# A change to a kernel

A Trainium2 kernel in Tile. Each change is traced through the code before it is run; then its result is given, and at the end why.

## The inputs

From the reference program:

~~~python
D_MODEL = 1024
BATCH = 1
SEQ = 512
DEPTH = 2
GRID_W = 64
CTX_LEN = 256
HEAD_DIM = 64
NA_HEADS = 8
NA_WIDTH = NA_HEADS * HEAD_DIM
WIN_R = 8
WIN_C = 16
GQA_Q_HEADS = 8
GQA_KV_HEADS = 2
GQA_GROUP = GQA_Q_HEADS // GQA_KV_HEADS
GQA_WIDTH = GQA_Q_HEADS * HEAD_DIM
GQA_KV_WIDTH = GQA_KV_HEADS * HEAD_DIM
Q_BLOCK = 128
ROPE_THETA = 10000.0
ROT_AXIS = HEAD_DIM // 2
EPS = 1e-6
SPLIT_SIZES = (NA_WIDTH, NA_WIDTH, GQA_KV_WIDTH, GQA_KV_WIDTH,
               NA_WIDTH, GQA_WIDTH, NA_WIDTH, GQA_WIDTH, D_MODEL, D_MODEL)
KV_COLS = 2 * NA_WIDTH + 2 * GQA_KV_WIDTH
IN_COLS = sum(SPLIT_SIZES)
NORM_EPS = 1e-6
CONV_K = 4
ATTN_HEADS = 8
ATTN_HEAD_DIM = 64
ATTN_WIDTH = ATTN_HEADS * ATTN_HEAD_DIM
DILATED_PATTERNS = ((128, 1), (512, 4), (2048, 16))
ATTN_BLOCK = 128
LRU_WIDTH = D_MODEL // 2
LRU_BLOCKS = 8
LRU_C = 8.0
AB_IN = 3 * ATTN_WIDTH + 2 * LRU_WIDTH
DN_HEADS = 8
DN_HEAD_DIM = 128
DN_WIDTH = DN_HEADS * DN_HEAD_DIM
DN_CHUNK = 64
XA_HEADS = 4
N_MEM = 256
def setup_inputs(seed=0):
    out = dict(first_inputs(seed))
    for name, value in second_inputs(seed + 1).items():
        if name != "x":
            out[name + "_2"] = value
    return out
def setup_inputs(seed=0):
    import zlib
    import numpy as np
    out = dict(_drawn_inputs(seed))
    spreads = {}
    factors = {'norm_g': 2.904,
     'q_norm_a': 8.0,
     'k_norm_a': 8.0,
     'q_norm_b': 8.0,
     'k_norm_b': 8.0,
     'rpb': 8.0,
     'ffn1_norm_2': 4.397,
     'mix_norm_2': 2.752,
     'xa_norm_2': 8.0,
     'xa_mem_norm_2': 8.0,
     'ffn2_norm_2': 5.421,
     'lru_b_a_2': 8.0,
     'lru_b_x_2': 8.0,
     'dn_o_norm_2': 5.628,
     'final_norm_2': 2.786}
    for name, (base, spread) in spreads.items():
        noise = np.random.default_rng([zlib.crc32(name.encode()), seed]).standard_normal(out[name].shape)
        drawn = base * np.exp(spread * noise) if base else spread * noise
        out[name] = __import__('jax').numpy.asarray(drawn.astype(out[name].dtype))
    for name, factor in factors.items():
        out[name] = (out[name] * factor).astype(out[name].dtype)
    return out
~~~

## The kernel

This version passes the check below. Parts that the changes do not touch are left out, as marked.

~~~python
# ... lines 1 to 4 stand in the diff
from concourse._compat import with_exitstack
F32 = mybir.dt.float32
F32R = mybir.dt.float32r
I32 = mybir.dt.int32
AF = mybir.ActivationFunctionType
OP = mybir.AluOpType
AX = mybir.AxisListType
P = 128
# ... lines 13 to 15 left out
L = 256
T = S + L
NT = 6
DEPTH = 2
# ... lines 20 to 26 left out
_CST = {}
_off = 0
for _n, _w in (("ident", 128), ("perm", 128), ("triu", 128), ("incl", 128),
               ("ones", 128), ("sel", 2)):
    _CST[_n] = (_off, _off + _w)
    _off += _w
CST_W = _off
# ... lines 34 to 48 left out
class Net:
    def __init__(self, ctx, tc, I):
        self.ctx, self.tc, self.nc, self.I = ctx, tc, tc.nc, I
        self.cp = ctx.enter_context(tc.tile_pool(name="cp", bufs=1))
        self.sm = ctx.enter_context(tc.tile_pool(name="sm", bufs=3))
        self.wst = ctx.enter_context(tc.tile_pool(name="wst", bufs=3))
# ... lines 55 to 79 stand in the diff
        self.perm = perm
        cols = self.cp.tile([P, COL_W], F32, name="cols", tag="cols")
        nc.sync.dma_start(cols, I["cols"])
        self.col = {n: cols[:, a:b] for n, (a, b) in _COL.items()}
    def bcast_row(self, ap, n, name, pool=None):
        t = (pool or self.cp).tile([P, n], F32, name=name, tag=name)
# ... lines 86 to 92 left out
        s = self.wst.tile([P, 1024], F32, name="ws", tag="ws")[:, :n]
        self.nc.sync.dma_start(s, src)
        h = self.whi.tile([P, 1024], F32R, name="wh", tag="wh")[:, :n]
# ... lines 96 to 98 left out
    def mm3(self, pt, items, first=True, last=True):
        mm, n = self.nc.tensor.matmul, len(items)
        for i, (sh, sl, mh, ml) in enumerate(items):
            mm(pt, sh, mh, start=first and i == 0, stop=False)
            mm(pt, sh, ml, start=False, stop=False)
            mm(pt, sl, mh, start=False, stop=last and i == n - 1)
    def small(self, shape, name, dt=F32, bufs=3):
        return self.sm.tile(shape, dt, name=name, tag=name, bufs=bufs)
    def rsqrt(self, src, n, mul, add, bufs=3):
# ... lines 108 to 116 left out
        for _ in range(3):
# ... lines 118 to 122 left out
        ps = self.psum()
# ... lines 124 to 137 left out
class Start:
    def __init__(self, net):
        self.net = net
        nc, sm = net.nc, net.sm
        self.mod = [net.cp.tile([P, 24, 2], F32, name=f"mod{l}", tag=f"mod{l}") for l in range(DEPTH)]
        self.A = [net.cp.tile([P, 8, 2], F32, name=f"modA{l}", tag=f"modA{l}") for l in range(DEPTH)]
        self.gate = [net.cp.tile([P, 8, 2], F32, name=f"modG{l}", tag=f"modG{l}") for l in range(DEPTH)]
        self.kd = [net.dram([P, 8 * L], f"xak{l}") for l in range(DEPTH)]
        self.vd = [net.dram([P, 2 * D], f"xav{l}") for l in range(DEPTH)]
    def silu_c(self):
        net, nc = self.net, self.net.nc
# ... lines 149 to 151 left out
        self.sT = net.cp.tile([P, 8, 4], F32R, name="sT", tag="sT")
        nc.scalar.activation(self.sT[:, :, 0:2], s, AF.Copy)
        nc.vector.tensor_tensor(self.sT[:, :, 2:4], s, self.sT[:, :, 0:2].bitcast(F32), op=OP.subtract)
    def ada(self, l, pool):
        net, nc = self.net, self.net.nc
        steps = []
# ... lines 158 to 166 stand in the diff
                    nc.tensor.matmul(st["ps"][:4, :], self.sT[:, 2 * q + k, :], w[:, k, :],
                                     start=(q == 0 and k == 0 and i == 0), stop=(q == 3 and k == 1 and i == 1))
            if q == 3:
                y = pool.tile([4, 512], F32, name="yada", tag="yada", bufs=2)
                nc.scalar.activation(y, st["ps"][:4, :], AF.Copy)
                for j in range(4):
                    at = (4 * g + j) * 2
                    nc.tensor.matmul(st["mod"][:, at:at + 2], y[:, j * P:(j + 1) * P], net.c["sel"][:4, :],
                                     start=True, stop=True)
            if g == 5 and q == 3:
                mod = self.mod[l]
                b = net.col["b_ada"][:, 24 * l:24 * l + 24]
                nc.vector.tensor_tensor(mod, st["mod"][:, :48].rearrange("p (a b) -> p a b", b=2),
                                        b.unsqueeze(2).to_broadcast([P, 24, 2]), op=OP.add)
                g_ = net.col["norm_g"][:, 8 * l:8 * l + 8]
                nc.vector.scalar_tensor_tensor(self.A[l], mod[:, 8:16, :], 1.0,
                                               g_.unsqueeze(2).to_broadcast([P, 8, 2]), op0=OP.add, op1=OP.mult)
                nc.vector.tensor_scalar(self.gate[l], mod[:, 16:24, :], 0.5, None, op0=OP.mult)
# ... lines 185 to 188 left out
    def memory(self, pool):
        net, nc = self.net, self.net.nc
        self.mem = pool.tile([P, 8, L], F32, name="memT", tag="memT", bufs=1)
        nc.sync.dma_start(self.mem, net.I["memT"].rearrange("(c p) t -> p c t", p=P))
        acc = pool.tile([P, L], F32, name="macc", tag="macc", bufs=1)
        for c in range(8):
            sq = acc if c == 0 else pool.tile([P, L], F32, name="msq", tag="msq", bufs=2)
# ... lines 196 to 202 stand in the diff
        nc.vector.tensor_copy(r, net.rsqrt(ps[:, :2], 2, 1.0 / D, EPS))
        self.mr = r
        self.mrb = pool.tile([P, L], F32, name="mrb", tag="mrb", bufs=1)
        net.rows(r, range(2), self.mrb)
    def kv(self, l, pool):
        net, nc = self.net, self.net.nc
        steps = []
        st = {}
        def prep():
            mh = pool.tile([P, 8, L], F32R, name="mh", tag="mh", bufs=1)
            ml = pool.tile([P, 8, L], F32R, name="ml", tag="ml", bufs=1)
# ... lines 214 to 220 left out
        def kpiece(j):
            if j == 0:
# ... lines 223 to 229 stand in the diff
            nc.sync.dma_start(self.kd[l][:, j * L:(j + 1) * L], o)
        def vpiece(g, q):
# ... lines 232 to 238 stand in the diff
                if q == 3:
# ... lines 240 to 248 left out
class Block1:
    def __init__(self, net, start, ctx):
        self.net, self.start = net, start
        self.hp = ctx.enter_context(net.tc.tile_pool(name="hx", bufs=8))
# ... lines 253 to 265 left out
        net, nc = self.net, self.net.nc
        n = xs[0].shape[1]
        nt = n // P
        ps = net.psum()
# ... lines 270 to 276 left out
    def modulated(self, xs, l, i):
        net, nc = self.net, self.net.nc
        A, B = self.start.A[l], self.start.mod[l]
# ... lines 280 to 298 left out
    def head_norm(self, ps, nh, out):
        net, nc = self.net, self.net.nc
        n = nh * HD
        sq = self.bp.tile([P, 256], F32, name="hsq", tag="hsq")[:, :n]
# ... lines 303 to 308 left out
    def rope(self, x, nh, t, tabs, out):
# ... lines 310 to 313 left out
        sw = self.bp.tile([P, 256], F32, name="rsw", tag="rsw", bufs=1)[:, :nh * HD]
# ... lines 315 to 320 left out
    def stacked(self, src, nt, name):
        net, nc = self.net, self.net.nc
        hl = self.bp.tile([P, NT, P], F32R, name="hl", tag="hl")[:, :nt, :]
        nc.scalar.activation(hl[:, :, 0:HD], src, AF.Copy)
        nc.vector.tensor_tensor(hl[:, :, HD:P], src, hl[:, :, 0:HD].bitcast(F32), op=OP.subtract)
        out = self.bp.tile([P, T], F32R, name=name, tag=name)[:, :nt * P]
# ... lines 327 to 333 left out
    def swapped(self, a, name):
        net, nc = self.net, self.net.nc
        out = self.bp.tile([P, T], F32R, name=name, tag=name)
# ... lines 337 to 345 left out
    def weighted(self, po, p, parts, n0=0):
        net, nc = self.net, self.net.nc
        parts = sorted(parts, key=lambda a: a[0] - a[1])
        for g0 in range(0, len(parts), 4):
            g = parts[g0:g0 + 4]
            ps = net.psum("pT")
            pT = self.bp.tile([P, 512], F32, name="pT", tag="pT", bufs=3)
            for i, (a, b, _) in enumerate(g):
                nc.tensor.transpose(ps[:b - a, i * P:(i + 1) * P], p[:, a:b], net.ident)
            full = sum(b - a == P for a, b, _ in g)
# ... lines 356 to 361 left out
            evac(pT[:, :full * P], ps[:, :full * P])
            for i in range(full, len(g)):
                w = g[i][1] - g[i][0]
                evac(pT[:w, i * P:(i + 1) * P], ps[:w, i * P:(i + 1) * P])
            for i, (a, b, v) in enumerate(g):
                nc.tensor.matmul(po, pT[:b - a, i * P:(i + 1) * P], v,
                                 start=g0 + i == 0, stop=g0 + i == len(parts) - 1)
    def ctx_queries(self, qA, kA, kB, sums, po, vparts):
        net, nc = self.net, self.net.nc
        ps_ = []
        def first():
            ps = net.psum("pS")
            for b in range(2):
                self.scores(ps[:, b * L:(b + 1) * L], qA[:, S + b * P:S + (b + 1) * P], kA, kB, S, T)
            m = net.small([P, 2], "mctx")
            nc.vector.tensor_reduce(m, ps.rearrange("p (b k) -> p b k", b=2), AX.X, OP.min)
            p = self.bp.tile([P, T], F32, name="pc", tag="p", bufs=3)[:, :2 * L]
            for b in range(2):
                nc.scalar.activation(p[:, b * L:(b + 1) * L], ps[:, b * L:(b + 1) * L], AF.Exp, bias=m[:, b:b + 1],
                                     scale=-1.0, accum_out=sums[:, 4 + b:5 + b])
            ps_.append(p)
        def second():
            for b in range(2):
                self.weighted(po()[:, (4 + b) * HD:(5 + b) * HD], ps_[0],
                              [(b * L, b * L + P, vparts[0]), (b * L + P, b * L + L, vparts[1])])
        return first, second
    def pipeline(self, items, depth=2):
        for i in range(len(items) + depth):
            if i < len(items):
                items[i][0]()
            if i >= depth:
                items[i - depth][1]()
    def head_out(self, po, sums, nt, o):
        net, nc = self.net, self.net.nc
# ... lines 396 to 398 left out
        nc.vector.tensor_tensor(o, po[:, :nt * HD].rearrange("p (t d) -> p t d", d=HD),
                                r.unsqueeze(2).to_broadcast([P, nt, HD]), op=OP.mult)
    def na_proj(self, l, u):
        net, nc = self.net, self.net.nc
        nq = NT if l == 0 else 4
        kn = self.bp.tile([P, NT, 256], F32, name="kn", tag="kn", bufs=1)
        w = self.cols256(l, A_K + 256 * u)
        for t in range(NT):
            ps = net.psum()[:, :256]
            self.tok(t, w, ps)
            self.head_norm(ps, 4, kn[:, t, :])
        qn = self.bp.tile([P, NT, 256], F32, name="qn", tag="qn", bufs=2)
        w = self.cols256(l, A_Q + 256 * u)
        for t in range(nq):
            ps = net.psum()[:, :256]
            self.tok(t, w, ps)
            tmp = self.bp.tile([P, 256], F32, name="qt", tag="qt")
            self.head_norm(ps, 4, tmp)
            nc.gpsimd.tensor_tensor(out=qn[:, t, :].rearrange("p (h d) -> p h d", d=HD),
                                    in0=tmp.rearrange("p (h d) -> p h d", d=HD),
                                    in1=self.gna.unsqueeze(1).to_broadcast([P, 4, HD]), op=OP.mult)
        vr = self.bp.tile([P, NT, 256], F32, name="vr", tag="vr", bufs=1)
        w = self.cols256(l, A_V + 256 * u)
        for t in range(NT):
            ps = net.psum()[:, :256]
            self.tok(t, w, ps)
            nc.scalar.activation(vr[:, t, :], ps, AF.Copy)
        vs = self.bp.tile([P, 4, 256], F32, name="vs", tag="vs", bufs=1)
        nc.sync.dma_start(vs[0:64, :, :], vr[64:128, 0:4, :])
        nc.sync.dma_start(vs[64:128, 0:3, :], vr[0:64, 1:4, :])
        return kn, qn, vr, vs
    def na_base(self, l, u):
        net = self.net
# ... lines 432 to 447 left out
    def na_unit(self, l, u, kn, qn, vr, vs):
        net, nc = self.net, self.net.nc
        nq = NT if l == 0 else 4
        o = self.bp.tile([P, NT, 256], F32, name="o", tag="o", bufs=1)
        base = self.na_base(l, u)
        items = []
        for i in range(4):
            items += self.na_head(l, i, nq, kn, qn, vr, vs, base, o)
        self.pipeline(items)
        nc.sync.dma_start(self.units(self.od, l, u), o[:, :nq, :])
    def na_head(self, l, i, nq, kn, qn, vr, vs, base, o):
        net, nc = self.net, self.net.nc
        hs = slice(i * HD, (i + 1) * HD)
        st = {}
        def po():
# ... lines 463 to 466 left out
        def first(b):
            if b == 0:
# ... lines 469 to 471 left out
                st["qA"] = self.stacked(qn[:, :nq, hs], nq, "qA")
# ... lines 473 to 475 left out
            ps = net.psum("pS")
            self.scores(ps[:, :w], q, st["kA"], st["kB"], k0, k0 + w)
            self.scores(ps[:, w:w + L], q, st["kA"], st["kB"], S, T)
            n = w + L
            p = self.bp.tile([P, T], F32, name="p", tag="p", bufs=3)[:, :n]
# ... lines 481 to 484 left out
        def second(b):
# ... lines 486 to 492 left out
            parts += [(w, w + P, vr[:, 4, hs]), (w + P, w + L, vr[:, 5, hs])]
            self.weighted(po()[:, b * HD:(b + 1) * HD], p, parts)
            if b == nq - 1:
                self.head_out(po(), sums, nq, o[:, :nq, hs])
        items = [(lambda b=b: first(b), lambda b=b: second(b)) for b in range(4)]
        if l == 0:
            c = {}
            def cfirst():
                c["f"] = self.ctx_queries(st["qA"], st["kA"], st["kB"], sums, po, [vr[:, 4, hs], vr[:, 5, hs]])
                c["f"][0]()
            def csecond():
                c["f"][1]()
                self.head_out(po(), sums, nq, o[:, :nq, hs])
            items.append((cfirst, csecond))
        return items
    def gqa_tables(self, l):
        net, nc = self.net, self.net.nc
# ... lines 510 to 512 left out
        for n, s in (("q", -0.125), ("k", 1.0)):
            g = self.vecs[f"{n}_norm_b"]
            gs = self.bp.tile([P, HD], F32, name=f"g{n}s", tag=f"g{n}s", bufs=1)
            nc.vector.tensor_scalar(gs, g, s, None, op0=OP.mult)
            sw = self.bp.tile([P, HD], F32, name=f"g{n}w", tag=f"g{n}w", bufs=1)
# ... lines 518 to 520 left out
            C = self.bp.tile([P, 4, HD], F32, name=f"C{n}", tag=f"C{n}", bufs=1)
            Sn = self.bp.tile([P, 4, HD], F32, name=f"S{n}", tag=f"S{n}", bufs=1)
# ... lines 523 to 526 left out
    def normed_rope(self, ps, nh, t, n, out):
        nc = self.net.nc
        gs, tabs = self.tabs[n]
        tmp = self.bp.tile([P, 256], F32, name="qt", tag="qt")[:, :nh * HD]
# ... lines 531 to 537 left out
    def gqa_kv(self, l):
        net, nc = self.net, self.net.nc
        kb = self.bp.tile([P, NT, P], F32, name="kb", tag="kb", bufs=1)
        vb = self.bp.tile([P, NT, P], F32, name="vb", tag="vb", bufs=1)
        w = self.cols256(l, B_K)
        for t in range(NT):
            ps = net.psum()[:, :256]
            self.tok(t, w, ps)
            nc.scalar.activation(vb[:, t, :], ps[:, P:], AF.Copy)
            self.normed_rope(ps[:, :P], 2, t, "k", kb[:, t, :])
        return kb, vb
    def gqa_q(self, l, g):
        net = self.net
        qn = self.bp.tile([P, NT, 256], F32, name="qn", tag="qn", bufs=2)
        w = self.cols256(l, B_Q + 256 * g)
        for t in range(NT if l == 0 else 4):
            ps = net.psum()[:, :256]
            self.tok(t, w, ps)
            self.normed_rope(ps, 4, t, "q", qn[:, t, :])
        return qn
    def gqa_unit(self, l, g, kb, vb, qn):
        net, nc = self.net, self.net.nc
        nq = NT if l == 0 else 4
        o = self.bp.tile([P, NT, 256], F32, name="o", tag="o", bufs=1)
        gsl = slice(g * HD, (g + 1) * HD)
        kA = self.stacked(kb[:, :, gsl], NT, "kA")
        kB = self.swapped(kA, "kB")
        items = []
        for i in range(4):
            items += self.gqa_head(l, i, nq, kA, kB, qn, [vb[:, t, gsl] for t in range(NT)], o)
        self.pipeline(items)
        nc.sync.dma_start(self.units(self.od, l, 2 + g), o[:, :nq, :])
    def gqa_head(self, l, i, nq, kA, kB, qn, vs, o):
        net, nc = self.net, self.net.nc
        hs = slice(i * HD, (i + 1) * HD)
        st = {}
        def po():
            if "po" not in st:
                st["po"] = net.psum("po")
            return st["po"]
        sums = net.small([P, 2, NT], "sums2")
        tot = net.small([P, NT], "sums")
        def first(b):
            if b == 0:
                st["qA"] = self.stacked(qn[:, :nq, hs], nq, "qA")
            q = st["qA"][:, b * P:(b + 1) * P]
            ps, pc = net.psum("pS"), net.psum("pS")
            self.scores(ps, q, kA, kB, 0, S)
            self.scores(pc[:, :L], q, kA, kB, S, T)
            m = net.small([P, 2], "mgq")
            nc.vector.tensor_reduce(m[:, 0:1], ps, AX.X, OP.min)
            nc.vector.tensor_reduce(m[:, 1:2], pc[:, :L], AX.X, OP.min)
            m1 = net.small([P, 1], "mgq1")
            nc.vector.tensor_tensor(m1, m[:, 0:1], m[:, 1:2], op=OP.min)
            p = self.bp.tile([P, T], F32, name="p", tag="p", bufs=3)
            nc.scalar.activation(p[:, :S], ps, AF.Exp, bias=m1, scale=-1.0, accum_out=sums[:, 0, b:b + 1])
            nc.scalar.activation(p[:, S:], pc[:, :L], AF.Exp, bias=m1, scale=-1.0, accum_out=sums[:, 1, b:b + 1])
            st[b] = p
        def finish():
            nc.vector.tensor_tensor(tot[:, :4], sums[:, 0, :4], sums[:, 1, :4], op=OP.add)
            self.head_out(po(), tot, nq, o[:, :nq, hs])
        def second(b):
            self.weighted(po()[:, b * HD:(b + 1) * HD], st[b],
# ... lines 601 to 603 left out
        items = [(lambda b=b: first(b), lambda b=b: second(b)) for b in range(4)]
        if l == 0:
            c = {}
            def cfirst():
                c["f"] = self.ctx_queries(st["qA"], kA, kB, tot, po, vs[4:])
# ... lines 609 to 612 left out
            items.append((cfirst, csecond))
        return items
    def units(self, d, l, u):
        return d[l].rearrange("p (u t c) -> p u t c", u=4, t=NT)[:, u, :NT if l == 0 else 4, :]
    def zgate(self, l, u):
        net, nc = self.net, self.net.nc
        w = self.cols256(l, (A_Z, A_Z + 256, B_Z, B_Z + 256)[u])
        for t in range(NT if l == 0 else 4):
            ps = net.psum()[:, :256]
            self.tok(t, w, ps)
            z = self.bp.tile([P, 256], F32, name="z", tag="qt")
            nc.scalar.activation(z, ps, AF.Tanh, scale=0.5)
            nc.vector.scalar_tensor_tensor(z, z, 1.0, ps, op0=OP.add, op1=OP.mult)
            nc.sync.dma_start(self.units(self.zd, l, u)[:, t, :], z)
    def gated(self, l, u, n_):
        net, nc = self.net, self.net.nc
        nq = NT if l == 0 else 4
        o = self.bp.tile([P, nq, 256], F32, name="or", tag="or", bufs=2)
        nc.sync.dma_start(o, self.units(self.od, l, u))
        z = self.bp.tile([P, nq, 256], F32, name="zr", tag="or", bufs=2)
# ... lines 633 to 635 left out
        for f in range(2):
            hi = self.bp.tile([P, n_], F32R, name="ath", tag="at", bufs=8)
            lo = self.bp.tile([P, n_], F32R, name="atl", tag="at", bufs=8)
# ... lines 639 to 645 stand in the diff
                net.split(ps[:, :n * P], hi[:, sl], lo[:, sl])
# ... lines 647 to 649 left out
        return ((0, S), (S, T)) if l == 0 else ((0, S),)
# ... lines 651 to 664 stand in the diff
    def chunk(self, piece, nk):
        wh, wl = piece
        return [(wh[:, k, :], wl[:, k, :]) for k in range(nk)]
    def merge(self, l, emit):
        net, nc, I = self.net, self.net.nc, self.net.I
        n = T if l == 0 else S
        m3 = lambda dt, name: self.bp.tile([P, n], dt, name=name, tag="m3", bufs=18)
        first, merged = [], []
        for i, (wg, wo) in enumerate((("w_ga", "w_o_a"), ("w_gb", "w_o_b"))):
            gate = []
            for j in range(8):
                m = m3(F32, "mg")
                for pg, a, b in self.fm_h(self.chunk(net.weight(I[wg][l, j], 8), 8), l):
                    nc.scalar.activation(m[:, a:b], pg, AF.Tanh, scale=0.5)
                gate.append(m)
            at = self.gated(l, 2 * i, n) + self.gated(l, 2 * i + 1, n)
            for j in range(8):
# ... lines 682 to 684 left out
                for po, a, b in self.fm(self.chunk(wop, 8)[(j % 2) * 4:(j % 2) * 4 + 4], at, l):
                    nc.vector.scalar_tensor_tensor(m[:, a:b], m[:, a:b], 1.0, po, op0=OP.add, op1=OP.mult)
# ... lines 687 to 691 left out
                net.split(first[j], hi, lo)
# ... lines 693 to 699 stand in the diff
    def layer(self, l, emit_scope, open_xres=None):
        net, nc = self.net, self.net.nc
        with net.tc.tile_pool(name=f"att{l}", bufs=2) as self.bp:
            t = self.bp.tile([P, CSA_W], F32, name="csa", tag="csa", bufs=1)
            nc.sync.dma_start(t, net.I["csa"])
            self.ca = {n: t[:, a:b] for n, (a, b) in _CSA.items()}
            self.vecs = {}
            for n in ("q_norm_a", "k_norm_a", "q_norm_b", "k_norm_b"):
                self.vecs[n] = net.bcast_row(net.I[n][l], HD, f"v{n}{l}", self.bp)
            self.gna = self.bp.tile([P, HD], F32, name="gna", tag="gna", bufs=1)
# ... lines 710 to 728 stand in the diff
        xT = net.I["xT"].rearrange("(c p) t -> p c t", p=P)
# ... lines 730 to 740 left out
        net, nc = self.net, self.net.nc
# ... lines 742 to 773 left out
class Block2:
    def __init__(self, net, start, xres, ctx):
        self.net, self.start, self.x = net, start, xres
        self.np_ = ctx.enter_context(net.tc.tile_pool(name="norm", bufs=2))
    def norm(self, name, l):
        net, nc = self.net, self.net.nc
# ... lines 780 to 782 left out
        for c in range(8):
# ... lines 784 to 791 left out
            else:
# ... lines 793 to 799 stand in the diff
        self.rb = self.np_.tile([P, S], F32, name="rb", tag="rb", bufs=1)
        net.rows(self.r, range(4), self.rb)
    def pair(self):
# ... lines 803 to 815 stand in the diff
                sl = slice(t * P, (t + 1) * P)
# ... lines 817 to 819 left out
    def add(self, c, ps, scale=1.0):
        self.net.nc.vector.scalar_tensor_tensor(self.x[c], ps, scale, self.x[c], op0=OP.mult, op1=OP.add)
    def ffn(self, n, l):
        net, nc = self.net, self.net.nc
        win, wout = net.I[f"{n}_w_in"], net.I[f"{n}_w_out"]
        self.norm(f"{n}_norm_2", l)
        with net.tc.tile_pool(name=f"{n}{l}", bufs=3) as pool:
            for k0, kn in ((0, 8), (8, 8), (16, 6)):
                hid = []
                for j in range(k0, k0 + kn):
                    pg = self.fm(win[l, j], self.h)
                    pu = self.fm(win[l, 22 + j], self.h)
                    t = pool.tile([P, S], F32, name="g", tag="g")
                    nc.vector.tensor_tensor(t, pg, self.rb, op=OP.mult)
# ... lines 834 to 862 left out
    def conv(self, ps, w, pool, bias=None):
        net, nc = self.net, self.net.nc
# ... lines 865 to 868 left out
        if bias is None:
# ... lines 870 to 875 left out
    def lru(self, pool):
        net, nc, I = self.net, self.net.nc, self.net.I
# ... lines 878 to 894 left out
        for c in range(4):
            xc = self.conv(self.fm(I["ab_fm"][8 + c], self.h), [cw[:, 4 * i + c:4 * i + c + 1] for i in range(4)],
# ... lines 897 to 903 stand in the diff
            u, a, v = th["a"], tile_("a"), tile_("v")
# ... lines 905 to 924 left out
    def dilated(self, pool):
        net, nc, I = self.net, self.net.nc, self.net.I
# ... lines 927 to 929 left out
        for t, ps in enumerate(self.tm(I["ab_v"])):
# ... lines 931 to 934 left out
        for j in range(4):
# ... lines 936 to 943 left out
            for i in range(2):
# ... lines 945 to 949 left out
                    nc.gpsimd.tensor_copy(z[off, :], zero[off, :])
# ... lines 951 to 967 stand in the diff
                    (nc.vector.tensor_copy if b % 2 else nc.scalar.copy)(pT[:, :n], pt[:, :n])
                    for t in range(b + 1):
                        nc.tensor.matmul(po[:, b * HD:(b + 1) * HD], pT[:, t * P:(t + 1) * P], v[:, t, hs],
# ... lines 971 to 973 left out
                nc.vector.tensor_tensor(o[:, :, hs], po[:, :4 * HD].rearrange("p (t d) -> p t d", d=HD),
                                        r.unsqueeze(2).to_broadcast([P, 4, HD]), op=OP.mult)
# ... lines 976 to 982 stand in the diff
        if scale is None:
# ... lines 984 to 988 left out
    def mixer0(self):
        net = self.net
        self.norm("mix_norm_2", 0)
        with net.tc.tile_pool(name="mix0", bufs=2) as pool:
# ... lines 993 to 999 left out
            for c in range(8):
# ... lines 1001 to 1011 stand in the diff
        v = pt[:, :64].rearrange("p (t a) -> p t a", a=16)
# ... lines 1013 to 1018 left out
        sp = self.softplus(x.rearrange("p t h -> p (t h)"), 32, pool)
# ... lines 1020 to 1026 stand in the diff
        nc.vector.tensor_copy(gc, pg[:, 0:32].rearrange("p (t h) -> p t h", h=8))
        gl = pg[:, 32:64].rearrange("p (t h) -> p t h", h=8)
# ... lines 1029 to 1032 left out
        nc.vector.tensor_tensor(dk, gl, gc, op=OP.subtract)
        nc.scalar.activation(dk, dk, AF.Exp)
# ... lines 1035 to 1041 stand in the diff
        nc.scalar.activation(sq, ps, AF.Square)
        ss = net.small([P, 4], "dss")
# ... lines 1044 to 1047 left out
    def head(self, h, pool):
        net, nc, I = self.net, self.net.nc, self.net.I
# ... lines 1050 to 1053 left out
        dc = {n: a[:, :, h] for n, a in self.dc.items()}
# ... lines 1055 to 1061 left out
        kd, kb = tl("kd", 2), tl("kb", 1)
        s = net.small([P, 4], "dns")
        nc.vector.tensor_tensor(s, rk, dc["dk"], op=OP.mult)
        nc.vector.tensor_tensor(q4(kd), q4(kps), bc(s), op=OP.mult)
# ... lines 1066 to 1083 stand in the diff
        nc.vector.tensor_tensor(q4(e), q4(ps), net.c["incl"].unsqueeze(1).to_broadcast([P, 4, P]), op=OP.add)
# ... lines 1085 to 1091 stand in the diff
            nc.tensor.matmul(pa[:, sl], xT["k"][:, sl], xT["q"][:, sl], start=True, stop=True)
        U, A = tl("U", 2), tl("A", 2)
        nc.vector.tensor_tensor(U, pl, e, op=OP.mult)
        nc.vector.tensor_tensor(A, pa, e, op=OP.mult)
# ... lines 1096 to 1099 left out
                                op=OP.subtract)
        for l in range(1, 7):
# ... lines 1102 to 1118 stand in the diff
            nc.vector.tensor_tensor(X, X, ps, op=OP.subtract)
        w = pool.tile([P, 4], F32, name="nw", tag="nw", bufs=5)
        nc.vector.scalar_tensor_tensor(w, rb, -1.0, dc["egc"], op0=OP.mult, op1=OP.mult)
        return dict(kT=xT["k"], qT=xT["q"], kd=kd, vb=vb, A=A, X=X, w=w, rq=rq, egc=dc["egc"], egl=dc["egl"])
    def step(self, t, hd, pool):
        net, nc = self.net, self.net.nc
        mm = nc.tensor.matmul
        sl = slice(t * P, (t + 1) * P)
        small = lambda name: pool.tile([P, P], F32, name=name, tag=f"st{name}", bufs=3)
# ... lines 1128 to 1134 stand in the diff
            nc.vector.scalar_tensor_tensor(R_, ps[:, 0:P], hd["w"][:, t:t + 1], R, op0=OP.mult, op1=OP.add)
# ... lines 1136 to 1146 stand in the diff
        else:
            nc.vector.tensor_tensor(hd["o"][:, t, :], po[:, :P], oq, op=OP.add)
        if t < 3:
            mm(po[:, P:2 * P], hd["kd"][:, sl], vn, start=True, stop=True)
            new = pool.tile([P, P], F32, name="state", tag="state", bufs=6)
            if st is None:
                nc.vector.tensor_copy(new, po[:, P:2 * P])
            else:
                nc.vector.scalar_tensor_tensor(new, st, hd["egl"][:, t:t + 1], po[:, P:2 * P],
                                               op0=OP.mult, op1=OP.add)
            hd["state"] = new
    def mixer1(self):
        net, nc, I = self.net, self.net.nc, self.net.I
        self.norm("mix_norm_2", 1)
        with net.tc.tile_pool(name="mix1", bufs=2) as pool:
# ... lines 1162 to 1192 left out
    def cross(self, l):
        net, nc, I = self.net, self.net.nc, self.net.I
        self.norm("xa_norm_2", l)
        with net.tc.tile_pool(name=f"xa{l}", bufs=2) as pool:
# ... lines 1197 to 1208 left out
            for j in range(8):
# ... lines 1210 to 1212 left out
                net.split(ps, hi, lo)
# ... lines 1214 to 1224 stand in the diff
                    m = net.small([P, 1], "mxa")
                    nc.vector.tensor_reduce(m, ps, AX.X, OP.max)
                    nc.vector.scalar_tensor_tensor(m, m, -1.0, rs[:, b:b + 1], op0=OP.mult, op1=OP.mult)
                    p = pool.tile([P, L], F32, name="xp", tag="xpp", bufs=4)
# ... lines 1229 to 1232 left out
                    for i in range(2):
                        nc.tensor.transpose(pt[i][:, sl], p[:, i * P:(i + 1) * P], net.ident)
                pT = []
                for i in range(2):
                    hi = pool.tile([P, S], F32R, name="xph", tag="xpT", bufs=8)
                    lo = pool.tile([P, S], F32R, name="xpl", tag="xpT", bufs=8)
                    net.split(pt[i], hi, lo)
# ... lines 1240 to 1246 stand in the diff
                    xs.append((hi, lo))
            for c in range(8):
                self.add(c, self.fm(I["xa_wo"][l, c], xs))
    def final(self, out):
        net, nc = self.net, self.net.nc
        self.norm(None, 0)
        with net.tc.tile_pool(name="fin", bufs=3) as pool:
# ... lines 1254 to 1258 left out
def model(ctx, tc, I, out, stop=None):
    net = Net(ctx, tc, I)
    net.setup()
    xstack = ctx.enter_context(ExitStack())
# ... lines 1263 to 1269 stand in the diff
            interleave(st.ada(0, pool), st.kv(0, pool))
            b1.h = [b1.modulated(b1.x0[i], 0, i) for i in range(2)]
            interleave(st.ada(1, pool), st.kv(1, pool))
        def open_xres():
# ... lines 1274 to 1280 stand in the diff
            tc.nc.sync.dma_start(out[c * P:(c + 1) * P, :], b1.xres[c])
# ... lines 1282 to 1297 left out
def _constants():
    import numpy as np
# ... lines 1300 to 1306 left out
    cst = np.concatenate([np.asarray(c[n], f) for n in _CST], axis=1)
# ... lines 1308 to 1321 left out
    for b, k0, w in ((0, 0, 24), (1, 8, 32), (3, 40, 24)):
        ck = k0 + np.arange(w)[None, :]
        c_ = 16 * b + cq
        cs = np.clip(c_ - 8, 0, 48)
# ... lines 1326 to 1331 left out
    return {"cst": cst, "csa": csa, "lev": lev, "datab": datab}
def _layout(x):
    import numpy as np
# ... lines 1335 to 1346 left out
    a["xT"] = np.concatenate([toks, x["ctx"][0]], axis=0).T
# ... lines 1348 to 1382 left out
_INS = ["x", "c", "ctx", "c_ctx", "w_ada", "b_ada", "norm_g", "w_in", "q_norm_a", "k_norm_a", "q_norm_b", "k_norm_b",
# ... lines 1384 to 1388 left out
def build(nc, arrays, out_shape, stop=None):
    args = {n: nc.dram_tensor(f"in_{n}_dram", a.shape, F32, kind="ExternalInput").ap() for n, a in arrays.items()}
    out = nc.dram_tensor("out_0_dram", out_shape, F32, kind="ExternalOutput").ap()
    with tile.TileContext(nc, schedule_with_timeline_sim=True) as tc, ExitStack() as ctx:
        model(ctx, tc, args, out, stop)
def prepare(inputs):
    import numpy as np
    arrays = _layout({n: np.asarray(inputs[n]) for n in _INS})
    arrays.update(_constants())
    return {n: np.ascontiguousarray(a) for n, a in arrays.items()}
def kernel(**inputs):
    import concourse.bacc as _bacc
    from concourse.bass_utils import run_bass_kernel_spmd as _run
# ... lines 1402 to 1404 left out
    r = _run(nc, [{f"in_{n}_dram": a for n, a in arrays.items()}], core_ids=[0])
    return r.results[0]["out_0_dram"].T[None].copy()
~~~

## The check

Each version is built for the chip and then run in the instruction-level simulator with its race detector on. The run must end, and the outputs must be finite and agree with the reference within bounds. A version can fail by a data race, a semaphore race, a deadlock, NaN or inf, wrong values, a read of memory that it has not written, or a refusal by the build. The simulator fills memory that was never written with NaN and refuses most reads of bytes that still belong to an earlier tile. Tile gives a tile its slot at its first write; tiles of one tag take their slots in the order in which the code first writes them, while other ready work may be reordered; a deadlock over slots is found when the kernel is built.

## Change 1, to the kernel above

~~~diff
--- before.py
+++ after.py
@@ -1,4 +1,4 @@
-from contextlib import ExitStack, contextmanager
+from contextlib import ExitStack
 import concourse.bass as bass
 import concourse.tile as tile
 from concourse import mybir
@@ -55,25 +55,21 @@
         self.whi = ctx.enter_context(tc.tile_pool(name="whi", bufs=4))
         self.wlo = ctx.enter_context(tc.tile_pool(name="wlo", bufs=4))
         self.dp = ctx.enter_context(tc.tile_pool(name="dp", bufs=1, space=bass.MemoryType.DRAM))
-        self.npp = 0
+        self.pp = ctx.enter_context(tc.tile_pool(name="pp", bufs=1, space=bass.MemoryType.PSUM))
+        self.nps = 0
     def psum(self, tag="ps"):
-        if tag not in self.banks:
-            tag = "ps"
-        return self.pp.tile([P, 512], F32, name=tag, tag=tag, bufs=self.banks[tag])
-    @contextmanager
-    def psums(self, **banks):
-        self.npp += 1
-        with self.tc.tile_pool(name=f"pp{self.npp}", bufs=1, space=bass.MemoryType.PSUM) as self.pp:
-            self.banks = banks
-            yield
+        if tag is None:
+            tag = ("ps", "pS", "ps", "pT", "ps", "pS", "ps", "po")[self.nps % 8]
+            self.nps += 1
+        return self.pp.tile([P, 512], F32, name=tag, tag=tag, bufs=dict(ps=4, pS=2, pT=1, po=1)[tag])
     def dram(self, shape, name):
         return self.dp.tile(shape, F32, name=name, tag=name)
     def setup(self):
         nc, I = self.nc, self.I
-        cst = self.cp.tile([P, CST_W], F32, name="cst", tag="cst")
-        nc.sync.dma_start(cst, I["cst"])
-        self.cst = cst
-        self.c = {n: cst[:, a:b] for n, (a, b) in _CST.items()}
+        self.c = {}
+        for n, (a, b) in _CST.items():
+            self.c[n] = self.cp.tile([P, b - a], F32, name=f"c_{n}", tag=f"c_{n}")
+            nc.sync.dma_start(self.c[n], I["cst"][:, a:b])
         self.ident = self.c["ident"]
         perm = self.cp.tile([P, P], F32R, name="permr", tag="permr")
         nc.vector.tensor_copy(perm, self.c["perm"])
@@ -158,9 +154,9 @@
         st = {}
         def piece(g, q):
             if g == 0 and q == 0:
-                st["mod"] = net.psum()
+                st["mod"] = net.psum(None)
             if q == 0:
-                st["ps"] = net.psum()
+                st["ps"] = net.psum(None)
             wh, wl = net.weight(net.I["w_ada"][l, g, q], 2)
             for k in range(2):
                 for i, w in enumerate((wh, wl)):
@@ -196,7 +192,7 @@
             nc.scalar.activation(sq, self.mem[:, c, :], AF.Square)
             if c:
                 nc.vector.tensor_tensor(acc, acc, sq, op=OP.add)
-        ps = net.psum()
+        ps = net.psum(None)
         for t in range(2):
             nc.tensor.matmul(ps[:, t:t + 1], acc[:, t * P:(t + 1) * P], net.c["ones"][:, 0:1], start=True, stop=True)
         r = pool.tile([P, 2], F32, name="mr", tag="mr", bufs=1)
@@ -223,7 +219,7 @@
                 prep()
             mh, ml = st["m"]
             wh, wl = net.weight(net.I["xa_wk"][l, j], 8)
-            ps = net.psum()
+            ps = net.psum(None)
             net.mm3(ps[:, :L], [(wh[:, k, :], wl[:, k, :], mh[:, k, :], ml[:, k, :]) for k in range(8)])
             o = pool.tile([P, L], F32, name="ko", tag="ko", bufs=2)
             nc.vector.tensor_tensor(o, ps[:, :L], self.mrb, op=OP.mult)
@@ -232,7 +228,7 @@
             mh, ml = st["m"]
             wh, wl = net.weight(net.I["xa_wv"][l, g, q], 2)
             if q == 0:
-                st["v"] = [net.psum(), net.psum()]
+                st["v"] = [net.psum(None), net.psum(None)]
             for t in range(2):
                 net.mm3(st["v"][t], [(mh[:, 2 * q + k, t * P:(t + 1) * P], ml[:, 2 * q + k, t * P:(t + 1) * P],
                                       wh[:, k, :], wl[:, k, :]) for k in range(2)], first=q == 0, last=q == 3)
@@ -639,7 +635,7 @@
             for t0, n in ((0, 4), (4, nq - 4)):
                 if not n:
                     continue
-                ps = net.psum()
+                ps = net.psum(None)
                 for i in range(n):
                     nc.tensor.transpose(ps[:, i * P:(i + 1) * P], o[:, t0 + i, f * P:(f + 1) * P], net.ident)
                 sl = slice(t0 * P, (t0 + n) * P)
@@ -651,14 +647,14 @@
     def fm(self, w, xs, l):
         out = []
         for a, b in self.ranges(l):
-            ps = self.net.psum()[:, :b - a]
+            ps = self.net.psum(None)[:, :b - a]
             self.net.mm3(ps, [(wh, wl, h[:, a:b], lo[:, a:b]) for (wh, wl), (h, lo) in zip(w, xs)])
             out.append((ps, a, b))
         return out
     def fm_h(self, w, l):
         out = []
         for i, (a, b) in enumerate(self.ranges(l)):
-            ps = self.net.psum()[:, :b - a]
+            ps = self.net.psum(None)[:, :b - a]
             self.net.mm3(ps, [(wh, wl, h, lo) for (wh, wl), (h, lo) in zip(w, self.h[i])])
             out.append((ps, a, b))
         return out
@@ -693,7 +689,7 @@
                 merged.append((hi, lo))
         for i, (a, b) in enumerate(self.ranges(l)):
             for c in range(8):
-                ps = net.psum()[:, :b - a]
+                ps = net.psum(None)[:, :b - a]
                 net.mm3(ps, [(wh, wl, h[:, a:b], lo[:, a:b]) for (wh, wl), (h, lo)
                              in zip(self.chunk(net.weight(I["w_out"][l, c], 8), 8), merged)])
                 emit(c, i, ps)
@@ -710,19 +706,16 @@
             nc.vector.scalar_tensor_tensor(self.gna, self.vecs["q_norm_a"], -0.125,
                                            self.vecs["k_norm_a"], op0=OP.mult, op1=OP.mult)
             self.gqa_tables(l)
-            with net.psums(ps=4, pS=2, pT=1, po=1):
-                for u in range(2):
-                    self.na_unit(l, u, *self.na_proj(l, u))
-                kb, vb = self.gqa_kv(l)
-                qn = self.gqa_q(l, 0)
-            with net.psums(ps=2, pS=4, pT=1, po=1):
-                for g in range(2):
-                    self.gqa_unit(l, g, kb, vb, qn if g == 0 else self.gqa_q(l, 1))
-                for u in range(4):
-                    self.zgate(l, u)
+            for u in range(2):
+                self.na_unit(l, u, *self.na_proj(l, u))
+            kb, vb = self.gqa_kv(l)
+            for g in range(2):
+                self.gqa_unit(l, g, kb, vb, self.gqa_q(l, g))
+            for u in range(4):
+                self.zgate(l, u)
         if open_xres:
             self.xres = open_xres()
-        with net.psums(ps=8), net.tc.tile_pool(name=f"mrg{l}", bufs=2) as self.bp:
+        with net.tc.tile_pool(name=f"mrg{l}", bufs=2) as self.bp:
             emit_scope(self.bp)
     def first(self, pool):
         net, nc = self.net, self.net.nc
@@ -793,7 +786,7 @@
                 sq = self.np_.tile([P, S], F32, name="sq", tag="sq")
                 nc.scalar.activation(sq, self.x[c], AF.Square)
                 nc.gpsimd.tensor_tensor(out=acc, in0=acc, in1=sq, op=OP.add)
-        ps = net.psum()
+        ps = net.psum(None)
         for t in range(4):
             nc.tensor.matmul(ps[:, t:t + 1], acc[:, t * P:(t + 1) * P], net.c["ones"][:, 0:1], start=True, stop=True)
         self.r = net.rsqrt(ps[:, :4], 4, 1.0 / D, EPS)
@@ -803,13 +796,13 @@
         return (self.np_.tile([P, S], F32R, name="nh", tag="nh", bufs=16),
                 self.np_.tile([P, S], F32R, name="nl", tag="nh", bufs=16))
     def fm(self, src, xs, ps=None):
-        ps = self.net.psum() if ps is None else ps
+        ps = self.net.psum(None) if ps is None else ps
         wh, wl = self.net.weight(src, len(xs))
         self.net.mm3(ps, [(wh[:, k, :], wl[:, k, :], h, lo) for k, (h, lo) in enumerate(xs)])
         return ps
     def tm(self, src):
         net = self.net
-        out = [net.psum() for _ in range(4)]
+        out = [net.psum(None) for _ in range(4)]
         for q in range(4):
             wh, wl = net.weight(src[q], 2)
             for t in range(4):
@@ -897,7 +890,7 @@
                            pool, net.col["lru_conv_b_2"][:, c:c + 1])
             th = {}
             for n in "ax":
-                ps = net.psum()
+                ps = net.psum(None)
                 nc.tensor.matmul(ps, bd[n][:, c, :], xc, start=True, stop=True)
                 th[n] = tile_(f"th{n}")
                 nc.scalar.activation(th[n], ps, AF.Tanh, scale=0.5, bias=hb[n][:, c:c + 1])
@@ -951,17 +944,17 @@
                 net.split(qt[on, :], qh[on, :], ql[on, :])
                 hs = slice(h * HD, (h + 1) * HD)
                 sums = net.small([P, 4], "dsum")
-                po = net.psum()
+                po = net.psum(None)
                 for b in range(4):
                     n = (b + 1) * P
                     sl = slice(b * P, (b + 1) * P)
-                    ps = net.psum()[:, :n]
+                    ps = net.psum(None)[:, :n]
                     net.mm3(ps, [(qh[:, sl], ql[:, sl], kh[:, :n], kl[:, :n])])
                     p = pool.tile([P, S], F32, name="dp", tag="dp", bufs=3)
                     m = net.small([P, 1], "mda")
                     nc.vector.tensor_tensor_reduce(p[:, :n], ps, tab[:, S - n:], 1.0, BIG, OP.add, OP.min, m)
                     nc.scalar.activation(p[:, :n], p[:, :n], AF.Exp, bias=m, scale=-1.0, accum_out=sums[:, b:b + 1])
-                    pt = net.psum()
+                    pt = net.psum(None)
                     for t in range(b + 1):
                         nc.tensor.transpose(pt[:, t * P:(t + 1) * P], p[:, t * P:(t + 1) * P], net.ident)
                     pT = pool.tile([P, S], F32, name="dpT", tag="dpT", bufs=3)
@@ -976,7 +969,7 @@
         return o
     def transposed(self, o, at, scale=None):
         net, nc = self.net, self.net.nc
-        ps = net.psum()
+        ps = net.psum(None)
         for t in range(4):
             nc.tensor.transpose(ps[:, t * P:(t + 1) * P], o[:, t, at:at + P], net.ident)
         hi, lo = self.pair()
@@ -1001,11 +994,11 @@
                 self.add(c, self.fm(net.I["ab_w_out"][c], xs))
     def decays(self, pool):
         net, nc, I = self.net, self.net.nc, self.net.I
-        ps = net.psum()
+        ps = net.psum(None)
         self.fm(I["dn_ab"], self.h, ps[:16, :])
         ab = pool.tile([16, S], F32, name="ab", tag="ab", bufs=1)
         nc.vector.tensor_tensor(ab, ps[:16, :], self.rb[:16, :], op=OP.mult)
-        pt = net.psum()
+        pt = net.psum(None)
         for t in range(4):
             nc.tensor.transpose(pt[:, t * 16:(t + 1) * 16], ab[:, t * P:(t + 1) * P], net.ident[:16, :16])
         t3 = lambda name: pool.tile([P, 4, 8], F32, name=name, tag=f"dc{name}", bufs=1)
@@ -1020,7 +1013,7 @@
         nc.scalar.activation(al, al, AF.Exp)
         nc.vector.scalar_tensor_tensor(x, sp.rearrange("p (t h) -> p t h", h=8), -1.0,
                                        al.unsqueeze(1).to_broadcast([P, 4, 8]), op0=OP.mult, op1=OP.mult)
-        pg = net.psum()
+        pg = net.psum(None)
         g2 = x.rearrange("p t h -> p (t h)")
         nc.tensor.matmul(pg[:, 0:32], net.c["triu"], g2, start=True, stop=True)
         nc.tensor.matmul(pg[:, 32:64], net.c["ones"], g2, start=True, stop=True)
@@ -1035,7 +1028,7 @@
         self.dc = dict(beta=beta, gc=gc, ngc=ngc, egc=egc, egl=egl, dk=dk)
     def inv_norm(self, xT, pool):
         net, nc = self.net, self.net.nc
-        ps = net.psum()
+        ps = net.psum(None)
         for t in range(4):
             nc.tensor.transpose(ps[:, t * P:(t + 1) * P], xT[:, t * P:(t + 1) * P], net.ident)
         sq = pool.tile([P, S], F32, name="dsq", tag="dsq", bufs=2)
@@ -1066,18 +1059,18 @@
         rb = pool.tile([P, 4], F32, name="rkb", tag="rkb", bufs=5)
         nc.vector.tensor_tensor(rb, rk, dc["beta"], op=OP.mult)
         nc.vector.tensor_tensor(q4(kb), q4(kps), bc(rb), op=OP.mult)
-        ps = net.psum()
+        ps = net.psum(None)
         for t in range(4):
             nc.tensor.transpose(ps[:, t * P:(t + 1) * P], kb[:, t * P:(t + 1) * P], net.ident)
         kbT = tl("kbT", 1)
         nc.scalar.activation(kbT, ps, AF.Copy)
         _, rq = self.inv_norm(xT["q"], pool)
-        ps = net.psum()
+        ps = net.psum(None)
         for t in range(4):
             nc.tensor.transpose(ps[:, t * P:(t + 1) * P], xT["v"][:, t * P:(t + 1) * P], net.ident)
         vb = tl("vb", 2)
         nc.vector.tensor_tensor(q4(vb), q4(ps), bc(dc["beta"]), op=OP.mult)
-        ps = net.psum()
+        ps = net.psum(None)
         for t in range(4):
             nc.tensor.transpose(ps[:, t * P:(t + 1) * P], dc["gc"][:, t:t + 1].to_broadcast([P, P]), net.ident)
         e = tl("e", 2)
@@ -1085,7 +1078,7 @@
         for t in range(4):
             nc.scalar.activation(e[:, t * P:(t + 1) * P], e[:, t * P:(t + 1) * P], AF.Exp, bias=dc["ngc"][:, t:t + 1])
         nc.gpsimd.tensor_tensor(out=q4(e), in0=q4(e), in1=bc(rk), op=OP.mult)
-        pl, pa = net.psum(), net.psum()
+        pl, pa = net.psum(None), net.psum(None)
         for t in range(4):
             sl = slice(t * P, (t + 1) * P)
             nc.tensor.matmul(pl[:, sl], xT["k"][:, sl], kbT[:, sl], start=True, stop=True)
@@ -1102,17 +1095,17 @@
             B = tl("B", 2)
             nc.gpsimd.tensor_tensor(out=q4(B), in0=q4(U), in1=lev(l), op=OP.mult)
             Z, W = tl("Z", 2), tl("W", 2)
-            ps = net.psum()
+            ps = net.psum(None)
             for t in range(4):
                 sl = slice(t * P, (t + 1) * P)
                 nc.tensor.transpose(ps[:, sl], X[:, sl], net.ident)
             nc.scalar.activation(Z, ps, AF.Copy)
-            ps = net.psum()
+            ps = net.psum(None)
             for t in range(4):
                 sl = slice(t * P, (t + 1) * P)
                 nc.tensor.matmul(ps[:, sl], B[:, sl], Z[:, sl], start=True, stop=True)
             nc.scalar.activation(W, ps, AF.Copy)
-            ps = net.psum()
+            ps = net.psum(None)
             for t in range(4):
                 sl = slice(t * P, (t + 1) * P)
                 nc.tensor.matmul(ps[:, sl], W[:, sl], X[:, sl], start=True, stop=True)
@@ -1128,7 +1121,7 @@
         st = hd.get("state")
         R = hd["vb"][:, sl]
         if st is not None:
-            ps = net.psum()
+            ps = net.psum(None)
             mm(ps[:, 0:P], hd["kT"][:, sl], st, start=True, stop=True)
             mm(ps[:, P:2 * P], hd["qT"][:, sl], st, start=True, stop=True)
             R_ = small("R")
@@ -1136,11 +1129,11 @@
             R = R_
             oq = small("oq")
             nc.scalar.activation(oq, ps[:, P:2 * P], AF.Copy, scale=hd["egc"][:, t:t + 1])
-        pv = net.psum()
+        pv = net.psum(None)
         mm(pv[:, :P], hd["X"][:, sl], R, start=True, stop=True)
         vn = small("vn")
         nc.scalar.activation(vn, pv[:, :P], AF.Copy)
-        po = net.psum()
+        po = net.psum(None)
         mm(po[:, :P], hd["A"][:, sl], vn, start=True, stop=True)
         if st is None:
             nc.vector.tensor_copy(hd["o"][:, t, :], po[:, :P])
@@ -1214,11 +1207,11 @@
                 qs.append((hi, lo))
             xs = []
             for h in range(4):
-                pt = [net.psum(), net.psum()]
+                pt = [net.psum(None), net.psum(None)]
                 sums = net.small([P, 4], "xsum")
                 for b in range(4):
                     sl = slice(b * P, (b + 1) * P)
-                    ps = net.psum()[:, :L]
+                    ps = net.psum(None)[:, :L]
                     net.mm3(ps, [(qs[2 * h + i][0][:, sl], qs[2 * h + i][1][:, sl],
                                   kh[:, (2 * h + i) * L:(2 * h + i + 1) * L],
                                   kl[:, (2 * h + i) * L:(2 * h + i + 1) * L]) for i in range(2)])
@@ -1240,7 +1233,7 @@
                     pT.append((hi, lo))
                 for d in range(2):
                     at = [slice(i * D + (2 * h + d) * P, i * D + (2 * h + d + 1) * P) for i in range(2)]
-                    ps = net.psum()
+                    ps = net.psum(None)
                     net.mm3(ps, [(vh[:, at[i]], vl[:, at[i]], pT[i][0], pT[i][1]) for i in range(2)])
                     hi, lo = self.pair()
                     net.split(ps, hi, lo)
@@ -1263,7 +1256,7 @@
     with ExitStack() as one:
         st = Start(net)
         b1 = Block1(net, st, one)
-        with net.psums(ps=8), tc.tile_pool(name="start", bufs=2) as pool:
+        with tc.tile_pool(name="start", bufs=2) as pool:
             st.silu_c()
             st.memory(pool)
             b1.first(pool)
@@ -1274,7 +1267,6 @@
             pool = ctx.enter_context(tc.tile_pool(name="xres", bufs=1, side="right"))
             return [pool.tile([P, S], F32, name=f"xr{c}", tag=f"xr{c}") for c in range(8)]
         b1.run(open_xres)
-    ctx.enter_context(net.psums(ps=8))
     b2 = Block2(net, st, b1.xres, ctx)
     def dump():
         for c in range(8):
~~~

### Trace

**Step 1. The diff in order.**
- Import: `contextmanager` goes.
- `Net.__init__` opens one PSUM pool `pp`. `psum` now uses fixed tags ps=4, pS=2, pT=1, po=1. `psum(None)` walks an 8-entry tag list by `self.nps`. `psums` goes.
- `setup`: one `cst` tile becomes six tiles `c_*`, each with its own DMA.
- `ada`, `memory`, `kv`, `gated`, `fm`, `fm_h`, `merge`: `psum()` becomes `psum(None)`.
- `layer`: three `psums` scopes go; `gqa_q(l, 0)` moves into the loop; GQA now has pS=2 instead of 4.
- `Block2` (norm, fm, tm, lru, dilated, transposed, decays, inv_norm, head, step, cross): `psum(None)`.
- `model`: two `psums` scopes go.

**Step 2. Space.** Each tile is [P, 512] F32 = 2048 bytes, one bank. 4+2+1+1 = 8 banks, exactly the 8 banks per partition that the Trainium skill's PSUM page gives. No printed line opens another PSUM pool. The sum closes at 8.

**Step 3. Constants.** Widths are 5 × 128 and 2. `net.c["sel"][:4, :]`, `net.c["ones"][:, 0:1]` and `net.c["incl"]` each read a tile that its own `dma_start` fills. No printed line still reads `self.cst`. Total bytes barely change. Closed by `nc.sync.dma_start(self.c[n], I["cst"][:, a:b])`.

**Step 4. NA and GQA.** NA had the same 4/2/1/1 split. In GQA, does pS=2 suffice? `first(b)` takes `ps, pc`, two tiles, and reads both in the two `Exp` activations inside the same `first`. At the next `first` both predecessors have all accessors already emitted, so a third slot is never needed at once. `po` of head i is first used in `second(0)`, after `head_out` of head i-1, so one slot is enough. The `qn` order (g=0, then g=1) is unchanged, with 2 slots. Less overlap, no cycle.

**Step 5. Rule for the rotation.** The list is 0 ps, 1 pS, 2 ps, 3 pT, 4 ps, 5 pS, 6 ps, 7 po. A cycle arises if a tile is held while a later tile of its tag must be written before the held tile can finish, and the tag has no spare slot. Residues 3 and 7 have a single slot.

**Step 6. Start.** `memory` takes index 0. With `ada` ahead of `kv`, `mod` takes index 1 (pS) and holds one of two slots; with `kv` first it would be index 2 (ps). Per layer: `mod` 1, one `ps` for each of 6 g, 8 from `kpiece`, and 2 × 2 from `vpiece` (D/512 = 2 groups): 19. Other pS tiles (5, 9, 13, 17) can use the second slot in turn, slots coming from the free pool. Layer 1 begins at index 20: `mod` is ps (or pS at 21), again with a spare. A g accumulator or a `v` pair spans only a few allocations under a balanced interleave; `interleave` itself is not printed. After Start, nps = 1 + 38 = 39.

**Step 7. Merge.** In layer 0, each `i` takes 8×2 (`fm_h`) + 2 calls × 4 (`gated`) + 8×2 (`fm`) = 40, so 80; `w_out` adds 16: 96. In layer 1, 20 + 20 + 8 = 48. Pairs use consecutive indices, which never share a single-slot tag. nps = 39 + 144 = 183.

**Step 8. Up to the first mixer.** The order of Block2 calls is not printed; the input names go ffn1, mix, xa, ffn2. `ffn`: `norm` 1, `fm` 22 × 2 = 44; the output part is left out, and 3 chunks × 8 columns give 24. That is 69, so 252. `mixer0`'s `norm` makes 253. `lru` works in `for c in range(4)`, taking one conv `fm` and two gate banks each in printed lines, so it adds a multiple of 4 there; its order against `dilated` is unseen.

**Step 9. `dilated`.** Counted without `lru`, `tm` takes four: 253 to 256. Residues 5, 6, 7, 0 are pS, ps, po, ps, so four live tiles fit. For j=0, the q and k projections (lines left out, one `fm` each) take 257 and 258. Head i=0 then runs:
- `po = net.psum(None)` takes 259, residue 3: tag pT, the only slot.
- b=0: `ps` 260, `pt` 261. b=1: 262, 263. b=2: 264, 265.
- b=3: `ps` 266, `pt` 267, residue 3: tag pT again.

Independently of the base, `po` is n and the last `pt` is n + 1 + 2·3 + 1 = n + 8, so both always carry the same tag.

**Step 10. Does `po` still hold its slot then?** Its first write is the b=0 matmul `nc.tensor.matmul(po[:, b * HD:(b + 1) * HD], pT[:, t * P:...], v...)`. Its last writes are the b=3 matmuls, and its reader is `nc.vector.tensor_tensor(o[:, :, hs], po[:, :4 * HD]...)` after the loop. The b=3 matmuls read SBUF `pT`, copied from `pt` of b=3. So `pt` 267 waits for `po` 259 to be released, `po` waits for its b=3 matmuls, and those wait for `pt` 267. No reordering breaks this data cycle. Under the old `psums(ps=8)` there were eight interchangeable slots, so `po` could sit still while `pt` used another.

**Step 11. How fragile is the residue?** A head takes 9, a j takes 2 + 18 = 20. So, in this count, i=0 heads start at 259, 279, 299, 319: residues 3, 7, 3, 7, all single-slot. i=1 heads start at 268, 288, ...: residues 4, 0, with ps slots to spare. Modulo 4, merge, the `ffn` products, `tm` and `lru` contribute 0, so what matters is 39 + two norms + q, k = 43 ≡ 3. A shift of -1 would move the fault to the i=1 heads. A shift of +1 or +2, such as from `cross` (1+8+32+8 = 49) before the mixer, would escape.

**Step 12. Rest.** `cross` takes per head `pt` n, n+1, scores n+2 to n+5, values n+6, n+7: no repeat within 8. `inv_norm`, `head`, `pl, pa` and `step` hold tiles over few allocations. No new unwritten read appears, since accumulators still open with `start`.

**Step 13. Weighing.** The strongest finding is in `dilated`: tile n and tile n+8 share a tag, and the printed counts put n on a single-slot tag in the first head. That cycle holds on every schedule and would be found at build. The doubt is the unseen call order and the left-out projection lines. Forecast: a deadlock over the pT slot.

Verdict before the run: it deadlocks (chance of passing: 17 in 100).

### Result

The version deadlocked.

~~~text
DeadlockException: Deadlock detected!
Tile dqh_20055 (needed by I-20057, InstTensorCopy from kernel.py::943) is waiting for a slot of tag 'dq' of pool 'mix0' (bufs=6); all of that tag's slots are held by dqh_19690, dqh_19835, dqh_19910, dql_19691, dql_19836, dql_19911.
Tile pT_19676 (needed by I-19677, InstMatmult from kernel.py::959) is waiting for a slot of tag 'pT' (without tag= or offset=, a tile's tag is its name) of pool 'pp' (bufs=1); all of that tag's slots are held by pT_19622.
Tile wh_20246 (needed by I-20248, InstActivation from kernel.py::85) is waiting for a slot of tag 'wh' (without tag= or offset=, a tile's tag is its name) of pool 'whi' (bufs=4); all of that tag's slots are held by wh_19806, wh_19989, wh_20026, wh_20209.
Tile ws_20542 (needed by I-20543, InstDMACopy from kernel.py::90) is waiting for a slot of tag 'ws' (without tag= or offset=, a tile's tag is its name) of pool 'wst' (bufs=3); all of that tag's slots are held by ws_20244, ws_20478, ws_20510.
If the tiles on a line above must be live at the same time, raise bufs= for their tag or give some of them another tag.
  line 1396, in kernel: build(nc, arrays, (D, S))
  line 1384, in build: with tile.TileContext(nc, schedule_with_timeline_sim=True) as tc, ExitStack() as ctx:
~~~

## Trying a fix

Steps 9 and 10 found it: `pT_19676`, needed by the transposes of line 959, is the last `pt` of a `dilated` head; `pT_19622` is that head's `po`, eight rotation entries earlier, holding the only pT slot. The dq, wh and ws lines report other tiles waiting.

~~~diff
--- before.py
+++ after.py
@@ -945,5 +945,5 @@
                 hs = slice(h * HD, (h + 1) * HD)
                 sums = net.small([P, 4], "dsum")
-                po = net.psum(None)
+                po = net.psum()
                 for b in range(4):
                     n = (b + 1) * P
~~~

`po` now holds one of four `ps` slots on every head, while the score bank and `pt`, adjacent in the rotation, need at most one more. The eight-bank total stays. A head now takes eight entries, so later residues shift; but the other printed holders, such as `cross`, `tm` and `step`, stay within eight consecutive entries, which the banks cover from any start. The remaining risk lies in left-out lines that may hold a rotated tile longer. Chance of passing: 88 in 100.

The patched version passed the check.

The run confirms that `po` on tag `ps` clears the deadlock and that no other check fails; the patched version was not run on a chip. It cures the fault with one line and keeps the rotation for every other request. It gives up one of the four `ps` slots while a head lasts. The forecast's remark on left-out holders was a guess. Its sentence on the other printed holders was too wide: `mod` in `ada` is printed too, and it is held for its whole layer, over more than eight entries. By step 6 it falls on a tag with more than one slot, `ps` or `pS`, but a fixed tag would make that independent of the count.

## Why change 1 failed

The rule that decides the case is that a tile keeps its slot until its last access, so a tag with one slot cannot serve a second tile that the first one's last writes depend on. The slot counts are in `psum` (`pT=1`, `po=1`), and the waiting rule is the message's own. Before the change, `psums(ps=8)` gave every request in `dilated` one of eight slots of one tag, so the long-held accumulator left seven for the tiles of its trips.

On a chip. The build stops while the instructions are being ordered, so no program exists and nothing reaches a chip.

The trace in hindsight. The forecast was right. Steps 9 and 10 decided it, and their cycle and residue 3 hold; their indices are counted without `lru`.

Step 8 rested on unseen call order and on left-out `ffn` output lines, and step 9 on the left-out projections. The message settles the outcome of that doubt: the tag is `pT`, as residue 3 gives. The dq ids (19690, 19835, 19910, 20055) step by 145, 75, 145, so the stuck head is likely an i=0 head, 75 before 19690. Step 11's escaping shifts were not run. In the patched version a head's accumulator no longer takes a place in the rotation, so its tag does not depend on the residue at all.

To carry over. When PSUM requests rotate through a fixed tag list, find the tag of a long-held accumulator and of every later tile that its remaining writes depend on, not only the last. If one of them lands on the accumulator's tag and no slot of that tag can be freed before the accumulator is done, the build deadlocks. With one slot, a single such tile is enough.
